# HGRN2 block-score stage: separate key buffer, regrouped level steps, and TensorE matmuls issued in batches behind a named VectorE instruction

A Trainium2 kernel in Tile, reviewed for correctness before it was run.

## The reference

~~~python
import jax, jax.numpy as jnp
from jax import lax
import numpy as np
D_MODEL = 1024
BATCH = 1
SEQ = 1024
DEPTH = 1
D_RG = D_MODEL
RG_BLOCK_W = 256
RG_BLOCKS = D_RG // RG_BLOCK_W
CONV_W = 4
RG_C = 8.0
HG_EXPAND = 128
HG_HEADS = D_MODEL // HG_EXPAND
HG_DK = HG_EXPAND
HG_DV = D_MODEL // HG_HEADS
HG_CHUNK = 32
F_MIN = 1e-30
D_FF = 4 * D_MODEL
NORM_EPS = 1e-6
SPLIT_SIZES = (D_RG, D_RG, HG_HEADS * HG_DK, HG_HEADS * HG_DK, HG_HEADS * HG_DV, HG_HEADS * HG_DV, D_MODEL, D_MODEL)
D_IN = sum(SPLIT_SIZES)
SPLIT_POINTS = tuple(np.cumsum(SPLIT_SIZES)[:-1].tolist())
kernel_name = 'hybrid_rglru_hgrn2_gated_trunk'
def rms_norm(x, gain):
    xf = x.astype(jnp.float32)
    y = xf * lax.rsqrt(jnp.mean(xf * xf, axis=-1, keepdims=True) + NORM_EPS)
    return (y * gain.astype(jnp.float32)).astype(x.dtype)
def causal_depthwise_conv(x, w, b):
    y = lax.conv_general_dilated(
        x, w[:, None, :].astype(x.dtype), window_strides=(1,),
        padding=((CONV_W - 1, 0),), dimension_numbers=('NWC', 'WIO', 'NWC'),
        feature_group_count=x.shape[-1])
    return y + b.astype(x.dtype)
def rg_lru(x, w_r, b_r, w_i, b_i, lam):
    B_, S_, _ = x.shape
    xf = x.astype(jnp.float32)
    xb = xf.reshape(B_, S_, RG_BLOCKS, RG_BLOCK_W)
    r = jax.nn.sigmoid(jnp.einsum('bsnj,njk->bsnk', xb, w_r.astype(jnp.float32)).reshape(B_, S_, D_RG) + b_r.astype(jnp.float32))
    i = jax.nn.sigmoid(jnp.einsum('bsnj,njk->bsnk', xb, w_i.astype(jnp.float32)).reshape(B_, S_, D_RG) + b_i.astype(jnp.float32))
    log_a = -RG_C * r * jax.nn.softplus(-lam.astype(jnp.float32))
    a = jnp.exp(log_a)
    u = jnp.sqrt(jnp.maximum(-jnp.expm1(2.0 * log_a), 0.0)) * (i * xf)
    def combine(left, right):
        a1, b1 = left
        a2, b2 = right
        return a1 * a2, a2 * b1 + b2
    _, h = lax.associative_scan(combine, (a, u), axis=1)
    return h.astype(x.dtype)
def hgrn2_chunkwise(q, k, log_f, v):
    B_, S_, H, DK = q.shape
    DV = v.shape[-1]
    n_chunks = S_ // HG_CHUNK
    def to_chunks(t):
        return t.reshape(B_, n_chunks, HG_CHUNK, H, t.shape[-1]).transpose(1, 0, 3, 2, 4)
    causal = jnp.tril(jnp.ones((HG_CHUNK, HG_CHUNK), dtype=bool))
    def step(state, chunk):
        qc, kc, lfc, vc = chunk
        cum = jnp.cumsum(lfc, axis=2)
        o_inter = jnp.einsum('bhtk,bhkv->bhtv', qc * jnp.exp(cum), state)
        rel = cum[:, :, :, None, :] - cum[:, :, None, :, :]
        decay = jnp.where(causal[:, :, None], jnp.exp(jnp.minimum(rel, 0.0)), 0.0)
        scores = jnp.einsum('bhtsk,bhsk->bhts', qc[:, :, :, None, :] * decay, kc)
        o_intra = jnp.einsum('bhts,bhsv->bhtv', scores, vc)
        last = cum[:, :, -1, :]
        k_to_end = kc * jnp.exp(jnp.minimum(last[:, :, None, :] - cum, 0.0))
        state = jnp.exp(last)[..., None] * state + jnp.einsum('bhsk,bhsv->bhkv', k_to_end, vc)
        return state, o_inter + o_intra
    state0 = jnp.zeros((B_, H, DK, DV), jnp.float32)
    _, o = lax.scan(step, state0, (to_chunks(q), to_chunks(k), to_chunks(log_f), to_chunks(v)))
    return o.transpose(1, 0, 3, 2, 4).reshape(B_, S_, H, DV)
def hybrid_mixer(h, lower_bound, w_in, conv_w, conv_b, w_r, b_r, w_i, b_i, lam, hg_norm, w_out):
    B_, S_, _ = h.shape
    proj = h @ w_in
    xa, ga, q, f, v, g, m_a, m_b = jnp.split(proj, SPLIT_POINTS, axis=-1)
    xa = causal_depthwise_conv(xa, conv_w, conv_b)
    y_a = rg_lru(xa, w_r, b_r, w_i, b_i, lam) * jax.nn.gelu(ga)
    qf = jax.nn.silu(q.astype(jnp.float32)).reshape(B_, S_, HG_HEADS, HG_DK)
    zf = f.astype(jnp.float32).reshape(B_, S_, HG_HEADS, HG_DK)
    lb = lower_bound.reshape(HG_HEADS, HG_DK)
    sig = jax.nn.sigmoid(zf)
    f_gate = lb + (1.0 - lb) * sig
    log_f = jnp.log(jnp.maximum(f_gate, F_MIN))
    kf = (1.0 - lb) * jax.nn.sigmoid(-zf)
    vf = v.astype(jnp.float32).reshape(B_, S_, HG_HEADS, HG_DV)
    o = rms_norm(hgrn2_chunkwise(qf, kf, log_f, vf), hg_norm)
    y_b = o.reshape(B_, S_, HG_HEADS * HG_DV).astype(h.dtype) * jax.nn.silu(g)
    y = jax.nn.sigmoid(m_a) * y_a + jax.nn.sigmoid(m_b) * y_b
    return y @ w_out
def setup_inputs(seed: int = 0) -> dict:
    key = jax.random.key(seed)
    ks = jax.random.split(key, 20)
    f32 = jnp.float32
    nrm = lambda k, shape, scale: jax.random.normal(k, shape, f32) * scale
    a_c = jax.random.uniform(ks[10], (DEPTH, D_RG), f32, minval=0.9, maxval=0.999)
    a0 = a_c ** (1.0 / RG_C)
    lam = jnp.log(a0) - jnp.log1p(-a0)
    return {
        'x': jax.random.normal(ks[0], (BATCH, SEQ, D_MODEL), f32),
        'lb_logits': nrm(ks[1], (DEPTH, HG_HEADS * HG_DK), 0.1),
        'norm_mix': 1.0 + nrm(ks[2], (DEPTH, D_MODEL), 0.02),
        'w_in': nrm(ks[3], (DEPTH, D_MODEL, D_IN), D_MODEL ** -0.5),
        'conv_w': nrm(ks[4], (DEPTH, CONV_W, D_RG), CONV_W ** -0.5),
        'conv_b': nrm(ks[5], (DEPTH, D_RG), 0.02),
        'w_r': nrm(ks[6], (DEPTH, RG_BLOCKS, RG_BLOCK_W, RG_BLOCK_W), RG_BLOCK_W ** -0.5),
        'b_r': nrm(ks[7], (DEPTH, D_RG), 0.02),
        'w_i': nrm(ks[8], (DEPTH, RG_BLOCKS, RG_BLOCK_W, RG_BLOCK_W), RG_BLOCK_W ** -0.5),
        'b_i': nrm(ks[9], (DEPTH, D_RG), 0.02),
        'lam': lam,
        'hg_norm': 1.0 + nrm(ks[11], (DEPTH, HG_DV), 0.02),
        'w_out': nrm(ks[12], (DEPTH, D_MODEL, D_MODEL), D_MODEL ** -0.5),
        'norm_mlp': 1.0 + nrm(ks[13], (DEPTH, D_MODEL), 0.02),
        'w_up': nrm(ks[14], (DEPTH, D_MODEL, D_FF), D_MODEL ** -0.5),
        'w_down': nrm(ks[15], (DEPTH, D_FF, D_MODEL), D_FF ** -0.5),
        'norm_final': 1.0 + nrm(ks[16], (D_MODEL,), 0.02),
    }
def reference(x, lb_logits, norm_mix, w_in, conv_w, conv_b, w_r, b_r, w_i, b_i, lam, hg_norm, w_out, norm_mlp, w_up, w_down, norm_final):
    sm = jax.nn.softmax(lb_logits.astype(jnp.float32), axis=0)
    lower_bounds = jnp.clip(jnp.cumsum(sm, axis=0) - sm[0], 0.0, 1.0)
    for l in range(DEPTH):
        h = rms_norm(x, norm_mix[l])
        x = x + hybrid_mixer(h, lower_bounds[l], w_in[l], conv_w[l], conv_b[l], w_r[l], b_r[l],
                             w_i[l], b_i[l], lam[l], hg_norm[l], w_out[l])
        h = rms_norm(x, norm_mlp[l])
        x = x + jnp.square(jax.nn.relu(h @ w_up[l])) @ w_down[l]
    return rms_norm(x, norm_final)
_drawn_inputs = setup_inputs
def setup_inputs(seed=0):
    import zlib
    import numpy as np
    out = dict(_drawn_inputs(seed))
    spreads = {}
    factors = {'norm_mix': 4.769,
     'b_r': 49.143,
     'b_i': 40.889,
     'hg_norm': 21.941,
     'norm_mlp': 13.672,
     'norm_final': 8.175,
     'conv_b': 4.785}
    for name, (base, spread) in spreads.items():
        noise = np.random.default_rng([zlib.crc32(name.encode()), seed]).standard_normal(out[name].shape)
        drawn = base * np.exp(spread * noise) if base else spread * noise
        out[name] = __import__('jax').numpy.asarray(drawn.astype(out[name].dtype))
    for name, factor in factors.items():
        out[name] = (out[name] * factor).astype(out[name].dtype)
    return out
~~~

## The kernel before

This version passed the check below.

Parts that the change does not touch are left out, as marked.

~~~python
from contextlib import ExitStack
import numpy as np
import concourse.bass as bass
import concourse.tile as tile
from concourse import mybir
from concourse._compat import with_exitstack
from concourse.masks import make_identity
F32 = mybir.dt.float32
F32R = mybir.dt.float32r
U8 = mybir.dt.uint8
AF = mybir.ActivationFunctionType
ALU = mybir.AluOpType
PSUM = bass.MemoryType.PSUM
DRAM = bass.MemoryType.DRAM
P = 128
D = 1024
S = 1024
T = 512
NC = S // T
NPAIR = 4
EPS = 1e-6
F_MIN = 1e-30
GELU_C = 0.7978845608028654
GROUPS = {"xa": 0, "ga": 1, "q": 2, "f": 3, "v": 4, "g": 5, "ma": 6, "mb": 7}
ORDER = ("v", "xa", "q", "f", "rg", "g", "mb", "ga", "ma")
N_PAIR_TILES = 17
MIX_TILES = NPAIR * N_PAIR_TILES
OUT_TILES = 8
QUADS = 16
LEVELS = (2, 8)
PV_LB, PV_CB, PV_BR, PV_BI, PV_LAM, PV_CW, PV_HG = 0, 8, 16, 24, 32, 40, 72
PV_N = 73
@with_exitstack
def trunk(ctx: ExitStack, tc: tile.TileContext, x, wts, mlp, pv, gains, mask_f, mask_u, out):
    nc = tc.nc
    V, A, G, PE = nc.vector, nc.scalar, nc.gpsimd, nc.tensor
    const = ctx.enter_context(tc.tile_pool(name="const", bufs=1))
    wp = ctx.enter_context(tc.tile_pool(name="wp", bufs=1))
    ps = ctx.enter_context(tc.tile_pool(name="ps", bufs=1, space=PSUM))
    dram = ctx.enter_context(tc.tile_pool(name="dram", bufs=1, space=DRAM))
    def opened(name, **how):
        cm = tc.tile_pool(name=name, bufs=1, reuse_waits="tile", **how)
        return cm.__enter__(), lambda: cm.__exit__(None, None, None)
    a2y, close_y = opened("a2y")
    a2h, close_h = opened("a2h")
    def bank(tag, name):
        return ps.tile([P, 512], F32, tag=tag, name=name, bufs={"pj": 4, "sc": 2, "hg": 2}[tag])
# ... lines 48 to 51 left out
    ready, made = {}, [0]
    in_order = [True]
    def keep(ins):
        if in_order[0]:
            tc.keep_in_program_order(ins)
    def split(src, h, lo):
        keep(A.copy(h, src))
        keep(V.tensor_tensor(out=lo, in0=src, in1=h.bitcast(F32), op=ALU.subtract))
    def raw_tile(name):
        return wp.tile([P, 1024], F32, tag="raw", name=name, bufs=4)
# ... lines 62 to 65 left out
    def split_w(i, raw):
        h = wp.tile([P, 1024], F32R, tag="w", name=f"wH{i}", bufs=6)
        lo = wp.tile([P, 1024], F32R, tag="w", name=f"wL{i}", bufs=6)
# ... lines 69 to 72 left out
    def fill_w(n):
        while made[0] < min(n, len(seq)):
            i = seq[made[0]]
            raw = raws.pop(0) if raws else load_w(i)
            ready[made[0]] = split_w(i, raw)
            made[0] += 1
# ... lines 79 to 85 left out
    def mm3(o, ah, al, bh, bl, first, last, goes_on=False):
        how = {"skip_group_check": True} if goes_on else {}
        PE.matmul(o, ah, bh, start=first, stop=False, **how)
        PE.matmul(o, ah, bl, start=False, stop=False, **how)
        PE.matmul(o, al, bh, start=False, stop=last, **how)
    ident = const.tile([P, P], F32, tag="ident", name="ident")
    make_identity(nc, ident)
    pvt = const.tile([P, PV_N], F32, tag="pvt", name="pvt")
    eps_t = const.tile([P, 1], F32, tag="eps", name="eps_t")
    G.memset(eps_t, EPS)
    mhalf = const.tile([P, 8], F32, tag="mhalf", name="mhalf")
    G.memset(mhalf, -0.5)
    def gain_tile(i):
        g = const.tile([P, D], F32, tag="gain", name=f"gain{i}", bufs=1)
        nc.scalar.dma_start(g, gains[i : i + 1, :].to_broadcast([P, D]))
        return g
    def norm_rows(xt, xn, gain, name):
        r = const.tile([P, 1], F32, tag="rstd", name=f"rstd_{name}", bufs=4)
# ... lines 104 to 107 left out
    def transposed(xn, dst, tt, name):
        for h in range(2):
            pt = bank("hg", f"xT_{name}_{h}")
            for k in range(4):
                PE.transpose(pt[:, k * P : (k + 1) * P], xn[:, (4 * h + k) * P : (4 * h + k + 1) * P], ident)
            cut = slice(tt * P, (tt + 1) * P)
            split(pt.rearrange("p (k t) -> p k t", k=4), dst[0][h][:, :, cut], dst[1][h][:, :, cut])
    def a2_set(pool, name):
        return [
            [pool.tile([P, 4, T], F32R, tag="a2", name=f"{name}{q}{h}", bufs=4) for h in range(2)] for q in ("H", "L")
# ... lines 118 to 120 left out
    xt_cm = tc.tile_pool(name="xt", bufs=2)
    xt_pool = xt_cm.__enter__()
    def tile_x(name):
        return xt_pool.tile([P, D], F32, tag="xt", name=name)
    x2d = [dram.tile([P, D], F32, tag=f"x2_{t}", name=f"x2_{t}") for t in range(8)]
    gain0 = []
    mix = tc.tile_pool(name="mix", bufs=1)
    m = mix.__enter__()
    def mt(tag, name, shape=(P, T), dt=F32, bufs=1):
        return m.tile(list(shape), dt, tag=tag, name=name, bufs=bufs)
    mf = mt("mf", "mf", (P, 32))
    mu = mt("mu", "mu", (P, 7, 8, 32), U8)
    def small_inputs():
        nc.sync.dma_start(pvt, pv)
        nc.sync.dma_start(mf, mask_f)
        mu32 = mt("kT", "mu32", (P, 4, P)).rearrange("p a b -> p (a b)")[:, : 7 * 32]
        mu32 = mu32.rearrange("p (i b t) -> p i b t", i=7, b=1)
        nc.sync.dma_start(mu32, mask_u)
        return mu32
    par = const.tile([P, 8, 8], F32, tag="par", name="par")
    lbl = pvt[:, PV_LB : PV_LB + 8]
    lam = pvt[:, PV_LAM : PV_LAM + 8]
    lb, omlb, sp4 = par[:, 0, :], par[:, 1, :], par[:, 2, :]
    t3, t4, t5, t6 = (par[:, i, :] for i in range(3, 7))
    def parameters():
        tc.keep_in_program_order(V.tensor_tensor(out=t3, in0=lbl, in1=lbl, op=ALU.max))
        V.tensor_tensor(out=t3, in0=lbl, in1=t3, op=ALU.subtract)
        A.activation(t4, t3, AF.Sigmoid, scale=-1.0)
        A.activation(t3, t3, AF.Sigmoid)
        V.reciprocal(t4, t4)
        V.tensor_tensor(out=t3, in0=t3, in1=t4, op=ALU.mult)
        V.reciprocal(t4, t3)
        V.tensor_tensor(out=t3, in0=t3, in1=t4, op=ALU.mult)
        V.tensor_tensor(out=lb, in0=t3, in1=t3, op=ALU.subtract)
        V.tensor_scalar(lb, lb, 0.0, 1.0, op0=ALU.max, op1=ALU.min)
        V.tensor_scalar(omlb, lb, -1.0, 1.0, op0=ALU.mult, op1=ALU.add)
        V.tensor_scalar(t3, lam, -1.0, None, op0=ALU.mult)
        V.tensor_tensor(out=t4, in0=t3, in1=lam, op=ALU.min)
        A.activation(t4, t4, AF.Sigmoid)
        V.tensor_scalar(t5, t4, -1.0, 2.0, op0=ALU.mult, op1=ALU.add)
        V.reciprocal(t5, t5)
        V.tensor_tensor(out=t4, in0=t4, in1=t5, op=ALU.mult)
        V.tensor_tensor(out=t5, in0=t4, in1=t4, op=ALU.mult)
        V.tensor_scalar(t6, t5, 1.0 / 17, 1.0 / 15, op0=ALU.mult, op1=ALU.add)
        for n in (13, 11, 9, 7, 5, 3, 1):
            V.tensor_tensor(out=t6, in0=t6, in1=t5, op=ALU.mult)
            V.tensor_scalar(t6, t6, 1.0 / n, None, op0=ALU.add)
        V.tensor_tensor(out=t6, in0=t6, in1=t4, op=ALU.mult)
        V.tensor_scalar(t3, t3, 0.0, None, op0=ALU.max)
        V.scalar_tensor_tensor(t3, t6, 2.0, t3, op0=ALU.mult, op1=ALU.add)
        V.tensor_scalar(sp4, t3, 4.0, None, op0=ALU.mult)
    xcar = const.tile([P, 8, 3], F32, tag="xcar", name="xcar")
    G.memset(xcar, 0.0)
    hcar = const.tile([P, 8], F32, tag="hcar", name="hcar")
    G.memset(hcar, 0.0)
    scar = mt("scar", "scar", (P, 8, P))
    scT = mt("scT", "scT", (P, 8, P))
    G.memset(scT, 0.0)
    hT = []
    X_TAGS = ("g1", "g2", "on", "xc")
    def first_norm(c):
        dst = a2_set(a2h, f"hT{c}")
        xts = []
        for tt in range(4):
            r = c * 4 + tt
            xt = mt(X_TAGS[tt], f"x{r}", (P, D)) if c == 0 else tile_x(f"x{r}")
            nc.sync.dma_start(xt, x[r * P : (r + 1) * P, :])
            xts.append(xt)
# ... lines 189 to 193 left out
        def rows(tt):
            xns[tt] = mt("f" if tt % 2 == 0 else "tmp", f"xn{c}{tt}", (P, D))
            norm_rows(xts[tt], xns[tt], gain0[0], f"x{c}{tt}")
        def weights(n):
# ... lines 198 to 211 left out
    def project(c, name):
        pp = [bank("pj", f"pj_{name}_{s}") for s in range(2)]
        for half in range(2):
            wh, wl = next_w()
# ... lines 216 to 221 left out
    def project_v(c, name):
        v = mt("v", f"v_{name}", (P, 4, 256))
        w = [next_w(), next_w()]
        for tt in range(4):
            pp = bank("pj", f"pv_{name}_{tt}")
            for k in range(8):
                hh, hl = kt(hT[c], k)
# ... lines 229 to 231 left out
                mm3(pp[:, :256], hh[:, cut], hl[:, cut], wh[:, cols], wl[:, cols], k == 0, k == 7)
            A.copy(v[:, tt, :], pp[:, :256])
        return v
    def conv(c, p, pp):
        xc = mt("xc", f"xc{c}{p}", (P, 2, T))
        for s in range(2):
            u = 2 * p + s
            xp = mt("xp", f"xp{c}{u}", (P, T + 16), bufs=2)
            V.tensor_copy(xp[:, 0:3], xcar[:, u, :])
            A.copy(xp[:, 3 : T + 3], pp[s])
            A.activation(
                xc[:, s, :],
# ... lines 244 to 263 left out
    def rg_lru(c, p, xc, xh, xl):
        wh, wl = next_w()
        hs = mt("h", f"h{c}{p}", (P, 2, T))
        for s in range(2):
            u = 2 * p + s
            pr, pi = bank("pj", f"pr{c}{u}"), bank("pj", f"pi{c}{u}")
            for o, k0 in ((pr, 0), (pi, 2)):
                for k in range(2):
                    cols = slice((k0 + k) * 256 + s * P, (k0 + k) * 256 + (s + 1) * P)
                    mm3(o, wh[:, cols], wl[:, cols], xh[:, k, :], xl[:, k, :], k == 0, k == 1)
            w = mt("rw", f"rw{c}{u}")
            A.activation(w, pr, AF.Sigmoid, bias=pvt[:, PV_BR + u : PV_BR + u + 1])
            A.activation(w, w, AF.Tanh, scale=sp4[:, u : u + 1])
            ig = mt("ri", f"ri{c}{u}")
            A.activation(ig, pi, AF.Sigmoid, bias=pvt[:, PV_BI + u : PV_BI + u + 1])
            V.tensor_scalar(w, w, 0.0, None, op0=ALU.max)
            rec = mt("rr", f"rr{c}{u}")
            V.tensor_scalar(rec, w, 1.0, None, op0=ALU.add)
            V.reciprocal(rec, rec)
            A.activation(w, w, AF.Sqrt)
            V.tensor_tensor(out=ig, in0=ig, in1=xc[:, s, :], op=ALU.mult)
            V.scalar_tensor_tensor(w, w, 2.0, rec, op0=ALU.mult, op1=ALU.mult)
            V.tensor_tensor(out=ig, in0=ig, in1=w, op=ALU.mult)
            V.tensor_scalar(rec, rec, 2.0, -1.0, op0=ALU.mult, op1=ALU.add)
            h = hs[:, s, :]
            V.tensor_tensor_scan(h, rec, ig, hcar[:, u : u + 1], op0=ALU.mult, op1=ALU.add)
            if c + 1 < NC:
                G.tensor_copy(hcar[:, u : u + 1], h[:, T - 1 : T])
        return hs
    def q_of(c, p, pp):
        q1 = mt("q1", f"q1{c}{p}", (P, 1792))[:, 0:1536].rearrange("p (a b) -> p a b", b=3)
        sg = mt("tmp", f"sq{c}{p}", (P, 2, T))
        r2 = lambda a: a.rearrange("p (a b) -> p a b", b=2)
        for s in range(2):
            b = slice(256 * s, 256 * s + 256)
            A.activation(sg[:, s, :], pp[s], AF.Sigmoid)
            V.tensor_tensor(out=q1[:, b, 0:2], in0=r2(sg[:, s, :]), in1=r2(pp[s]), op=ALU.mult)
        return q1
    def f_of(c, p, pp):
        ff = mt("f", f"f{c}{p}", (P, 2 * T))
        kk = mt("kk", f"kk{c}{p}", (P, 2 * T))
        for s in range(2):
            u = 2 * p + s
            f, k = ff[:, s * T : (s + 1) * T], kk[:, s * T : (s + 1) * T]
            A.activation(f, pp[s], AF.Sigmoid)
            A.activation(k, pp[s], AF.Sigmoid, scale=-1.0)
            V.tensor_scalar(f, f, omlb[:, u : u + 1], lb[:, u : u + 1], op0=ALU.mult, op1=ALU.add)
            V.tensor_scalar(k, k, omlb[:, u : u + 1], None, op0=ALU.mult)
        V.tensor_scalar(ff, ff, F_MIN, 1.0, op0=ALU.max, op1=ALU.min)
        return ff, kk
    def hgrn(c, p, q1, f, kk, v):
        nm = f"{c}{p}"
        mul = lambda o, a, b: V.tensor_tensor(out=o, in0=a, in1=b, op=ALU.mult)
        mul(q1[:, :, 2], q1[:, :, 1], f[:, 1::2])
        dd = mt("dd", f"dd{nm}", (P, 8, 32))
        def blocks(rhs, name):
            pt = bank("sc", f"sc{name}_{nm}")[:, : 8 * 48].rearrange("p (n t) -> p n t", n=8)
            for n in range(8):
                for b in range(4):
                    k = 4 * n + b
                    PE.matmul(
                        pt[32 * b : 32 * b + 32, n, :], kk[:, 32 * k : 32 * k + 32], rhs(k), start=True, stop=True
                    )
            return pt
        pt = blocks(lambda k: q1[:, 16 * k : 16 * k + 16, :], "1").rearrange("p n (a b) -> p n a b", b=3)
        d2 = dd.rearrange("p n (a b) -> p n a b", b=2)
        mf2 = mf.rearrange("p (a b) -> p a b", b=2).unsqueeze(1)
        mul(d2, pt[:, :, :, 0:2], mf2.to_broadcast([P, 8, 16, 2]))
        V.copy_predicated(dd[:, :, 1::2], mu[:, 0, :, 1::2], pt[:, :, :, 2])
        seg = mt("seg", f"seg{nm}", (P, 1536))
        f4 = f.rearrange("p (a b c) -> p a b c", b=4, c=2)
        qa = mt("qa", f"qa{nm}", (P, 1792)).rearrange("p (a b c) -> p a b c", b=7, c=2)
        mul(
            qa[:, :, 0:4, :],
            q1.rearrange("p (a b) c -> p a b c", b=4)[:, :, :, 0:3:2],
            f4[:, :, :, 0:1].to_broadcast([P, 128, 4, 2]),
        )
        mul(kk[:, 0::2], kk[:, 0::2], f[:, 1::2])
        t4 = seg[:, 0:512]
        mul(t4, f[:, 0::2], f[:, 1::2])
        qb = mt("q1", f"qb{nm}", (P, 1792)).rearrange("p (a b) -> p a b", b=56)
        off = 512
        def take(n):
            nonlocal off
            off += n
            return seg[:, off - n : off]
        for li, cw in enumerate(LEVELS):
            g = 256 // cw
            t4 = t4.rearrange("p (a b) -> p a b", b=4)
            q4 = qa if li == 0 else qb.rearrange("p a (b c) -> p a b c", c=cw)
            mul(q4[:, :, 5, :], q4[:, :, 3, :], t4[:, :, 2:3].to_broadcast([P, g, cw]))
            mul(q4[:, :, 4:7:2, :], q4[:, :, 2:6:3, :], t4[:, :, 1:2].unsqueeze(3).to_broadcast([P, g, 2, cw]))
            pt = blocks(lambda k: q4[:, k * g // 32 : (k + 1) * g // 32, 1:7, :], str(cw))
            pt = pt.rearrange("p n (a x) -> p (n a) x", x=6 * cw)
            dg = dd.rearrange("p n (a x) -> p (n a) x", x=4 * cw)
            for d, a in ((1, 0), (2, 3), (3, 5)):
                w = (4 - d) * cw
                m_ = mu[:, 3 * li + d, :, :].rearrange("p n (a x) -> p (n a) x", x=4 * cw)
                V.copy_predicated(dg[:, :, d * cw :], m_[:, :, d * cw :], pt[:, :, a * cw : a * cw + w])
            after = take(3 * g).rearrange("p (a b) -> p a b", b=3)
            before = take(2 * g).rearrange("p (a b) -> p a b", b=2)
            mul(before[:, :, 0], t4[:, :, 0], t4[:, :, 1])
            mul(after[:, :, 1], t4[:, :, 2], t4[:, :, 3])
            G.tensor_scalar(after[:, :, 2], t4[:, :, 3], 1.0, 0.0, op0=ALU.mult, op1=ALU.add)
            mul(before[:, :, 1], before[:, :, 0], t4[:, :, 2])
            mul(after[:, :, 0], t4[:, :, 1], after[:, :, 1])
            k4 = kk.rearrange("p (a b c) -> p a b c", b=4, c=cw)
            mul(k4[:, :, 0:3, :], k4[:, :, 0:3, :], after.unsqueeze(3).to_broadcast([P, g, 3, cw]))
            if li == 0:
                o4 = qb[:, :, 0:32].rearrange("p a (b x) -> p a b x", b=4)
                i4 = lambda j: qa[:, :, j, :].rearrange("p (a b) c -> p a b c", b=4)
                A.copy(o4[:, :, :, 0:2], i4(0))
                for j in range(1, 4):
                    m_ = t4[:, :, 0] if j == 1 else before[:, :, j - 2]
                    m_ = m_.rearrange("p (a b) -> p a b", b=4).unsqueeze(3).to_broadcast([P, 32, 4, 2])
                    mul(o4[:, :, :, 2 * j : 2 * j + 2], i4(j), m_)
            else:
                mul(q4[:, :, 1, :], q4[:, :, 1, :], t4[:, :, 0:1].to_broadcast([P, g, cw]))
                mul(q4[:, :, 2:4, :], q4[:, :, 2:4, :], before.unsqueeze(3).to_broadcast([P, g, 2, cw]))
            nxt = take(g)
            mul(nxt, before[:, :, 0], after[:, :, 1])
            t4 = nxt
        tc_ = t4
        qv = qb[:, :, 0:32]
        for b in range(4):
            G.tensor_scalar(
                scT[32 * b : 32 * b + 32, :, 32 * b : 32 * b + 32],
                dd[32 * b : 32 * b + 32, :, :],
                1.0,
                0.0,
                op0=ALU.mult,
                op1=ALU.add,
            )
        pt = bank("sc", f"sc32_{nm}")[:, :256].rearrange("p (n t) -> p n t", n=8)
        for n in range(8):
            for b in (0, 2):
                k = 4 * n + b
                PE.matmul(
                    pt[32 * b : 32 * b + 32, n, :],
                    kk[:, 32 * k : 32 * k + 32],
                    qb[:, k + 1, 0:32],
                    start=True,
                    stop=True,
                )
        for b in (0, 2):
            A.copy(scT[32 * b : 32 * b + 32, :, 32 * b + 32 : 32 * b + 64], pt[32 * b : 32 * b + 32, :, :])
        q8 = qv.rearrange("p (a e) c -> p a e c", e=2)
        k8 = kk.rearrange("p (a e c) -> p a e c", e=2, c=32)
        t8 = tc_.rearrange("p (a e) -> p a e", e=2)
        mul(q8[:, :, 1, :], q8[:, :, 1, :], t8[:, :, 0:1].to_broadcast([P, 16, 32]))
        mul(k8[:, :, 0, :], k8[:, :, 0, :], t8[:, :, 1:2].to_broadcast([P, 16, 32]))
        t64 = take(16)
        mul(t64, tc_[:, 0::2], tc_[:, 1::2])
        pt = bank("sc", f"sc64_{nm}").rearrange("p (n t) -> p n t", n=8)
        for n in range(8):
            PE.matmul(
                pt[0:64, n, :], kk[:, P * n : P * n + 64], qb[:, 4 * n + 2 : 4 * n + 4, 0:32], start=True, stop=True
            )
        A.copy(scT[0:64, :, 64:128], pt[0:64, :, :])
        q16 = qv.rearrange("p (a e d) c -> p a e d c", e=2, d=2)
        k16 = kk.rearrange("p (a e c) -> p a e c", e=2, c=64)
        t16 = t64.rearrange("p (a e) -> p a e", e=2)
        mul(k16[:, :, 0, :], k16[:, :, 0, :], t16[:, :, 1:2].to_broadcast([P, 8, 64]))
        qf = mt("qa", f"qf{nm}", (P, 1792))[:, 0:1024]
        qf5 = qf.rearrange("p (a b c d) -> p a b c d", b=2, c=2, d=32)
        A.copy(qf5[:, :, 0, :, :], q16[:, :, 0, :, :])
        mul(
            qf5[:, :, 1, :, :],
            q16[:, :, 1, :, :],
            t16[:, :, 0:1].unsqueeze(3).to_broadcast([P, 8, 2, 32]),
        )
        t128 = take(8)
        mul(t128, t64[:, 0::2], t64[:, 1::2])
        on = mt("on", f"on{nm}", (P, 8, P))
        ssq = mt("hssq", f"hssq{nm}", (P, 16), bufs=2)[:, 0:8]
        nkv = 3 if c + 1 == NC else 4
        pos = []
        for s in range(2):
            u = 2 * p + s
            pk = bank("hg", f"pk{c}{u}")
            for n in range(nkv):
                PE.transpose(pk[:, n * P : (n + 1) * P], kk[:, s * T + n * P : s * T + (n + 1) * P], ident)
            kT = mt("kT", f"kT{c}{u}", (P, 4, P))
            A.copy(kT[:, :nkv, :], pk[:, : nkv * P].rearrange("p (n k) -> p n k", n=nkv))
            pkv = bank("hg", f"pkv{c}{u}")
            vn = lambda n: v[:, n, s * P : (s + 1) * P]
            for n in range(nkv):
                PE.matmul(pkv[:, n * P : (n + 1) * P], kT[:, n, :], vn(n), start=True, stop=True)
            sn = mt("sn", f"sn{c}{u}", (P, 3, P))
            state = lambda n: scar[:, u, :] if n in (0, 4) else sn[:, n - 1, :]
            po = bank("hg", f"po{c}{u}")
            for n in range(4):
                only = c == 0 and n == 0
                on_ps = po[:, n * P : (n + 1) * P]
                PE.matmul(on_ps, scT[:, 4 * s + n, :], vn(n), start=True, stop=only)
                if not only:
                    at = s * T + n * P
                    PE.matmul(on_ps, qf[:, at : at + P], state(n), start=False, stop=True)
                if n < nkv:
                    kv = pkv[:, n * P : (n + 1) * P]
                    if only:
                        V.tensor_copy(state(1), kv)
                    else:
                        V.scalar_tensor_tensor(
                            state(n + 1), state(n), t128[:, 4 * s + n : 4 * s + n + 1], kv, op0=ALU.mult, op1=ALU.add
                        )
            for n in range(4):
                A.activation(
                    on[:, 4 * s + n, :], po[:, n * P : (n + 1) * P], AF.Square, accum_out=ssq[:, 4 * s + n : 4 * s + n + 1]
                )
            A.copy(on[:, 4 * s : 4 * s + 4, :], po.rearrange("p (n d) -> p n d", n=4))
        V.tensor_scalar(ssq, ssq, 1.0 / P, EPS, op0=ALU.mult, op1=ALU.add)
        rs = mt("hrs", f"hrs{nm}", (P, 8), bufs=2)
        G.tensor_tensor(out=rs, in0=ssq, in1=mhalf, op=ALU.pow)
        mul(on, on, rs.unsqueeze(2).to_broadcast([P, 8, P]))
        return on
    def gates(c, p, h, on, dst):
# ... lines 481 to 490 left out
        pa = project(c, f"ga{c}{p}")
        g1 = mt("g1", f"g1{c}{p}", (P, 2, T))
        t = mt("tmp", f"gel{c}{p}", (P, 2, T))
        for s in range(2):
            A.activation(t[:, s, :], pa[s], AF.Square)
            A.copy(g1[:, s, :], pa[s])
        V.tensor_scalar(t, t, 0.044715, 1.0, op0=ALU.mult, op1=ALU.add)
        V.tensor_tensor(out=t, in0=t, in1=g1, op=ALU.mult)
        A.activation(t, t, AF.Tanh, scale=GELU_C)
        V.scalar_tensor_tensor(g1, t, 1.0, g1, op0=ALU.add, op1=ALU.mult)
        pm = project(c, f"ma{c}{p}")
        for s in range(2):
            pt = bank("hg", f"poT{c}{p}{s}")
            for n in range(4):
                PE.transpose(pt[:, n * P : (n + 1) * P], on[:, 4 * s + n, :], ident)
            V.scalar_tensor_tensor(
                g2[:, s, :], pt, pvt[:, PV_HG : PV_HG + 1], g2[:, s, :], op0=ALU.mult, op1=ALU.mult
            )
        t = mt("tmp", f"sma{c}{p}", (P, 2, T))
        for s in range(2):
            A.activation(t[:, s, :], pm[s], AF.Sigmoid)
        V.scalar_tensor_tensor(g1, g1, 0.5, h, op0=ALU.mult, op1=ALU.mult)
        for s in range(2):
            V.tensor_tensor(out=t[:, s, :], in0=g1[:, s, :], in1=t[:, s, :], op=ALU.mult)
            V.tensor_tensor(out=t[:, s, :], in0=t[:, s, :], in1=g2[:, s, :], op=ALU.add)
            split(t[:, s, :], *kt(dst, 2 * p + s))
    def out_proj(c, ys, res, done, between=lambda: None):
        for hf in range(2):
            pp = [bank("pj", f"po{c}{hf}{tt}") for tt in range(4)]
            for j in range(4):
                wh, wl = next_w()
# ... lines 522 to 534 left out
    def res0(tt, hf):
        xs = xt_pool.tile([P, 512], F32, tag="xs", name=f"xs{tt}{hf}", bufs=2)
# ... lines 537 to 540 left out
    for c in range(NC):
        if c == 0:
            first_norm(0)
            mu32 = small_inputs()
        else:
            out_proj(0, ys, res0, done0, lambda: first_norm(1))
        ys = a2_set(a2y, f"y{c}")
        for p in range(NPAIR):
            v = project_v(c, f"{c}{p}")
            px = project(c, f"xa{c}{p}")
            if c == 0 and p == 0:
                parameters()
                tc.keep_in_program_order(V.tensor_copy(mu, mu32.to_broadcast([P, 7, 8, 32])))
            xc3 = conv(c, p, px)
            q1 = q_of(c, p, project(c, f"q{c}{p}"))
            f, kk = f_of(c, p, project(c, f"f{c}{p}"))
            with tc.high_priority(300):
                h = rg_lru(c, p, *xc3)
            on = hgrn(c, p, q1, f, kk, v)
            gates(c, p, h, on, ys)
    mix.__exit__(None, None, None)
    xt_cm.__exit__(None, None, None)
    close_h()
    PLAN = (
# ... lines 565 to 567 left out
    BANK = {"X": "pj", "Y": "sc", "Z": "hg"}
# ... lines 569 to 574 left out
    pad.tile([P, 56], F32, tag="pad", name="pad")
    h2p = [opened(f"h2{i}", side="right") for i in range(4)]
    HOME = {"T4": 0, "B22": 0, "T3": 0, "B21": 1, "n2": 2, "t1": 2, "B11": 3}
    n2p, close_n2 = opened("n2")
    gain1 = gain_tile(1)
    hop = {
        o: [h2p[HOME[o]][0].tile([P, 4, T], F32R, tag=o + q, name=f"h2{o}{q}") for q in ("H", "L")]
# ... lines 582 to 584 left out
    def second_norm(tt, half):
        cut = slice(tt * P, (tt + 1) * P)
        b = braw[tt, half] = n2p.tile([P, 2, T], F32, tag=f"b{half}", name=f"braw{tt}{half}", bufs=2 - half)
        t = tt + 4 * half
        xn = n2p.tile([P, D], F32, tag="xn", name=f"xn_h{t}", bufs=2)
        if half == 0:
            xs = n2p.tile([P, D], F32, tag="x2a", name=f"x2a{t}")
            nc.sync.dma_start(xs, x2d[t])
        else:
            xs = x2s[tt]
        norm_rows(xs, xn, gain1, f"h{t}")
        def op_split(src, o):
            split(src.rearrange("p (k t) -> p k t", k=4), hop[o][0][:, :, cut], hop[o][1][:, :, cut])
        for h in range(2):
            pt = bank("hg", f"xT_h{t}_{h}")
            for k in range(4):
                PE.transpose(pt[:, k * P : (k + 1) * P], xn[:, (4 * h + k) * P : (4 * h + k + 1) * P], ident)
            A.copy(b[:, h, :], pt)
            if (half, h) != (1, 0):
                op_split(b[:, h, :], {(0, 0): "B11", (0, 1): "B21", (1, 1): "B22"}[half, h])
# ... lines 605 to 609 left out
    for part in range(2):
        tts = (2 * part, 2 * part + 1)
        for tt in tts:
            x2s[tt] = n2p.tile([P, D], F32, tag="x2", name=f"x2s{tt}", bufs=2)
            nc.sync.dma_start(x2s[tt], x[(4 + tt) * P : (5 + tt) * P, :])
            second_norm(tt, 0)
        for hf in range(2):
            pp = {tt: bank("pj", f"po1{hf}{tt}") for tt in tts}
            for j in range(4):
                wh, wl = next_w()
# ... lines 620 to 640 left out
    def quad_steps(i, pools, raws=raw_tile):
        ops = ops_w[i] = {}
        s = []
        def sums():
            ra, rb = (r.rearrange("p (a b) -> p a b", a=2) for r in raw_q[i])
            a11, a21, a12, a22 = ra[:, 0, :], ra[:, 1, :], rb[:, 0, :], rb[:, 1, :]
# ... lines 647 to 652 left out
        def single():
            t = pools[0].tile([P, 2, 512], F32R, tag="w1", name=f"wA11{i}", bufs=2)
            split(raw_q[i][0][:, 0:512], t[:, 0, :], t[:, 1, :])
            ops["A11"] = (t[:, 0, :], t[:, 1, :])
        def pair(src, names):
            def go():
                h, lo = (pools[1].tile([P, 1024], F32R, tag="w", name=f"w{names[0]}{i}{q}", bufs=6) for q in "HL")
                split(src(), h, lo)
                for j, o in enumerate(names):
                    cols = slice(j * 512, (j + 1) * 512)
                    ops[o] = (h[:, cols], lo[:, cols])
            return go
        return {
            "sums": sums,
            "a": single,
            "b": pair(lambda: s[0], ("s1", "s2")),
            "c": pair(lambda: s[1], ("s3", "s4")),
            "d": pair(lambda: raw_q[i][1], ("A12", "A22")),
        }
    ust, close_ust = opened("ust")
    up, close_up = opened("up")
    U_GROUPS = (("B11", "B21"), ("B22",), ("t1", "T4"), ("n2", "T3"))
    u_d = {
        (q, g): dram.tile([P, 2 * len(g) * T], F32, tag=f"u{q}{g[0]}", name=f"u{q}{g[0]}")
# ... lines 677 to 681 left out
    def u_tile(pool, q, g, many):
        t = pool.tile([P, 2, len(g), T], F32R, tag=f"u{len(g)}", name=f"u{q}{g[0]}", bufs=many[len(g) - 1])
        u_ops[q].update({o: (t[:, 0, j, :], t[:, 1, j, :]) for j, o in enumerate(g)})
        return t
    def hidden(q, step):
        bk, wo, ho = PLAN[step]
        first = (q, bk) not in bank_of
        if first:
            bank_of[q, bk] = bank(BANK[bk], f"u{bk}{q}")
        if q not in b_of:
            b_of[q] = up.tile([P, 4, T], F32, tag="b", name=f"b{q}", bufs=2)
# ... lines 693 to 698 left out
        if step < 3:
            e_of[q, step] = up.tile([P, T], F32, tag="e", name=f"e{step}_{q}", bufs=4)
            A.copy(e_of[q, step], o)
        elif step < 6:
            at, e = {3: (0, 0), 4: (2, 1), 5: (3, 2)}[step]
            V.tensor_tensor(out=b[:, at, :], in0=o, in1=e_of.pop((q, e)), op=ALU.add)
            A.activation(b[:, at, :], b[:, at, :], AF.Relu, scale=-1.0 if at == 2 else 1.0)
            A.activation(b[:, at, :], b[:, at, :], AF.Square)
        else:
            A.activation(b[:, 1, :], o, AF.Relu, scale=-1.0)
            A.activation(b[:, 1, :], b[:, 1, :], AF.Square)
# ... lines 710 to 722 left out
    for q in (0, 1):
# ... lines 724 to 726 left out
        if q == 0:
            work[0]["sums"]()
        work[q]["d"]()
        hidden(q, 0)
        hidden(q, 3)
    work[0]["b"]()
    for q in range(QUADS):
        n = q + 1 if q + 1 < QUADS else QUADS + QUADS - 2
        if n > 1:
            work[n] = quad_steps(n, (w1p, wp))
        for step in range(7):
            if q < 2 and step in (0, 3):
                if q == 0 and step == 3:
                    work[0]["c"]()
                    work[1]["sums"]()
                continue
            hidden(q, step)
            if q == 0:
                if step > 4:
                    work[1]["b" if step == 5 else "c"]()
                continue
            if step == 1:
                load_quad(n)
            for k in {2: ("sums", "a", "b"), 5: ("c",), 6: ("d",)}.get(step, ()):
                work[n][k]()
        if q < QUADS - 1:
# ... lines 753 to 755 left out
    late_u, close_late_u = opened("late_u", side="right")
    hidden_ops(QUADS - 1, late_u, (2, 5), True)
    close_up()
    acc0, close_acc0 = opened("acc0", side="right")
# ... lines 760 to 763 left out
    x2 = [(acc0, acc1)[t // 4].tile([P, D], F32, tag="acc", name=f"acc{t}", bufs=4) for t in range(8)]
    def raw_late(name):
        return late_raw.tile([P, 1024], F32, tag="raw", name=name, bufs=4)
# ... lines 767 to 775 left out
    with tc.high_priority(160):
        load_quad(QUADS + order[1], raw_late)
        w_late = work[QUADS + order[1]] = quad_steps(QUADS + order[1], side[1][0], raw_late)
        for k in ("sums", "a", "b", "c", "d"):
            w_late[k]()
    for t in (0, 4, 1, 5, 2, 6, 3, 7):
        nc.scalar.dma_start(x2[t], x2d[t])
    gain2 = gain_tile(2)
    ADDS = (
# ... lines 785 to 788 left out
    def finish(t, hf, whole):
        cols = slice(hf * 512, (hf + 1) * 512)
        if t not in ssqs:
            ssqs[t] = const.tile([P, 2], F32, tag="ossq", name=f"ossq{t}", bufs=8)
# ... lines 793 to 795 left out
        if whole:
# ... lines 797 to 799 left out
            for h in range(2):
# ... lines 801 to 804 left out
                nc.sync.dma_start(out[t * P : (t + 1) * P, cols], x2[t][:, cols])
    for kb in range(n_kb):
        last = kb + 1 == n_kb
        qs = order[2 * kb : 2 * kb + 2]
        for half in range(2):
            pairs = (2 * half, 2 * half + 1)
            banks = {}
            if half == 1 and not last:
                nq = [QUADS + v for v in order[2 * kb + 2 : 2 * kb + 4]]
                for i in range(2):
                    load_quad(nq[i], raw_of[i])
                    work[nq[i]] = quad_steps(nq[i], side[i][0], raw_of[i])
            alone = last and half == 1
            for step, (bk, wo, uo), prs in [
                (i, plan, prs) for prs in ([(pr,) for pr in pairs] if alone else [pairs]) for i, plan in enumerate(PLAN)
            ]:
                first = (bk, prs[0]) not in banks
                for i, q in enumerate(qs):
                    wh, wl = ops_w[QUADS + q][wo]
                    uh, ul = u_ops[q][uo]
                    for pr in prs:
                        if first and i == 0:
                            banks[bk, pr] = bank(BANK[bk], f"d{bk}{kb}{pr}")
                        cut = slice(pr * P, (pr + 1) * P)
                        mm3(banks[bk, pr], uh[:, cut], ul[:, cut], wh, wl, first and i == 0, i == 1, not first)
# ... lines 830 to 835 left out
                if half == 1 and not last:
                    for i, k in {0: ((0, "sums"), (0, "a")), 2: ((0, "b"),), 3: ((1, "sums"), (1, "a")), 4: ((1, "b"),), 5: ((0, "c"),), 6: ((0, "d"), (1, "c"), (1, "d"))}.get(step, ()):
                        work[nq[i]][k]()
            if half == 1 and not last:
                for i in range(2):
                    load_u(order[2 * kb + 2 + i], *side[i][1:])
    for close in (close_acc1, close_late_raw, close_late_w1, close_late_w, close_acc0, close_late_u, close_pad, close_ust, close_w1):
        close()
# ... lines 844 to 847 left out
def _weights(w_in, w_r, w_i, w_out):
    tiles = []
    win = _pairs(w_in)
    for p in range(NPAIR):
        for name in ORDER:
            if name == "rg":
                r = np.concatenate([w_r[p].reshape(2, P, 256), w_i[p].reshape(2, P, 256)])
                tiles.append(r.transpose(1, 0, 2).reshape(1, P, 1024))
            else:
                tiles.append(win[GROUPS[name] * 4 + p])
    wo = w_out.reshape(4, 2, P, 2, 512).transpose(3, 0, 2, 1, 4)
# ... lines 859 to 868 left out
def _masks():
    s = (np.arange(P) % 32)[:, None]
    t = np.arange(32)[None, :]
    mu = np.zeros((P, 7, 1, 32), np.float32)
    mu[:, 0, 0, :] = (t % 2 == 1) & (s == t - 1)
    for i, c in enumerate(LEVELS):
        for d in (1, 2, 3):
            mu[:, 3 * i + d, 0, :] = (s // (4 * c) == t // (4 * c)) & (s // c == t // c - d)
    return (s == t).astype(np.float32), mu
def kernel(
    x, lb_logits, norm_mix, w_in, conv_w, conv_b, w_r, b_r, w_i, b_i, lam, hg_norm, w_out, norm_mlp, w_up, w_down,
    norm_final,
):
    import concourse.bacc as _bacc
    from concourse.bass_utils import run_bass_kernel_spmd as _run
    asf = lambda a: np.asarray(a)
    wts = _weights(asf(w_in)[0], asf(w_r)[0], asf(w_i)[0], asf(w_out)[0])
    rows = [asf(lb_logits)[0], asf(conv_b)[0], asf(b_r)[0], asf(b_i)[0], asf(lam)[0]] + [asf(conv_w)[0, j] for j in range(4)]
# ... lines 887 to 898 left out
    args = [nc.dram_tensor(n, a.shape, mybir.dt.from_np(a.dtype), kind="ExternalInput").ap() for n, a in arrays.items()]
    o = nc.dram_tensor("y_out", (S, D), F32, kind="ExternalOutput").ap()
# ... lines 901 to 905 left out
~~~

## The change

The chunk-local scores of the HGRN2 branch are built from many small TensorE matmuls interleaved with VectorE rescaling of the keys and queries in place. This version keeps the decayed keys in a new tile `kb` and writes the 64-wide operands straight into `kk` and `qf`, so the "1" and "2" blocks, and likewise the 32-wide and 64-wide blocks, no longer have an in-place update between them to wait for. The "1" and "2" blocks are then issued as one batch, as are the 32-wide and 64-wide blocks. NoSync edges from each matmul to the last VectorE multiply that prepares the batch (`together`) hold the batch together.

~~~diff
--- before.py
+++ after.py
@@ -310,81 +310,105 @@
             V.tensor_scalar(f, f, omlb[:, u : u + 1], lb[:, u : u + 1], op0=ALU.mult, op1=ALU.add)
             V.tensor_scalar(k, k, omlb[:, u : u + 1], None, op0=ALU.mult)
         V.tensor_scalar(ff, ff, F_MIN, 1.0, op0=ALU.max, op1=ALU.min)
         return ff, kk
+    def together(ins, behind):
+        no_sync = mybir.DependencyInfo(mybir.DependencyClass.NoSync, mybir.DependencyReason.DATA)
+        tc.add_manual_dep(ins.ins, behind.ins.name, no_sync, reason="together")
     def hgrn(c, p, q1, f, kk, v):
         nm = f"{c}{p}"
         mul = lambda o, a, b: V.tensor_tensor(out=o, in0=a, in1=b, op=ALU.mult)
-        mul(q1[:, :, 2], q1[:, :, 1], f[:, 1::2])
         dd = mt("dd", f"dd{nm}", (P, 8, 32))
-        def blocks(rhs, name):
-            pt = bank("sc", f"sc{name}_{nm}")[:, : 8 * 48].rearrange("p (n t) -> p n t", n=8)
+        def blocks(k_, rhs, name, behind, tag="sc"):
+            pt = bank(tag, f"sc{name}_{nm}")[:, : 8 * 48].rearrange("p (n t) -> p n t", n=8)
             for n in range(8):
                 for b in range(4):
                     k = 4 * n + b
-                    PE.matmul(
-                        pt[32 * b : 32 * b + 32, n, :], kk[:, 32 * k : 32 * k + 32], rhs(k), start=True, stop=True
+                    together(
+                        PE.matmul(
+                            pt[32 * b : 32 * b + 32, n, :], k_[:, 32 * k : 32 * k + 32], rhs(k), start=True, stop=True
+                        ),
+                        behind,
                     )
             return pt
-        pt = blocks(lambda k: q1[:, 16 * k : 16 * k + 16, :], "1").rearrange("p n (a b) -> p n a b", b=3)
-        d2 = dd.rearrange("p n (a b) -> p n a b", b=2)
-        mf2 = mf.rearrange("p (a b) -> p a b", b=2).unsqueeze(1)
-        mul(d2, pt[:, :, :, 0:2], mf2.to_broadcast([P, 8, 16, 2]))
-        V.copy_predicated(dd[:, :, 1::2], mu[:, 0, :, 1::2], pt[:, :, :, 2])
+        def own_block(pt):
+            pt = pt.rearrange("p n (a b) -> p n a b", b=3)
+            d2 = dd.rearrange("p n (a b) -> p n a b", b=2)
+            mf2 = mf.rearrange("p (a b) -> p a b", b=2).unsqueeze(1)
+            mul(d2, pt[:, :, :, 0:2], mf2.to_broadcast([P, 8, 16, 2]))
+            V.copy_predicated(dd[:, :, 1::2], mu[:, 0, :, 1::2], pt[:, :, :, 2])
+        def level_blocks(li, cw, pt):
+            pt = pt.rearrange("p n (a x) -> p (n a) x", x=6 * cw)
+            dg = dd.rearrange("p n (a x) -> p (n a) x", x=4 * cw)
+            for d, a in ((1, 0), (2, 3), (3, 5)):
+                w = (4 - d) * cw
+                m_ = mu[:, 3 * li + d, :, :].rearrange("p n (a x) -> p (n a) x", x=4 * cw)
+                V.copy_predicated(dg[:, :, d * cw :], m_[:, :, d * cw :], pt[:, :, a * cw : a * cw + w])
+        mul(q1[:, :, 2], q1[:, :, 1], f[:, 1::2])
         seg = mt("seg", f"seg{nm}", (P, 1536))
         f4 = f.rearrange("p (a b c) -> p a b c", b=4, c=2)
         qa = mt("qa", f"qa{nm}", (P, 1792)).rearrange("p (a b c) -> p a b c", b=7, c=2)
         mul(
             qa[:, :, 0:4, :],
             q1.rearrange("p (a b) c -> p a b c", b=4)[:, :, :, 0:3:2],
             f4[:, :, :, 0:1].to_broadcast([P, 128, 4, 2]),
         )
-        mul(kk[:, 0::2], kk[:, 0::2], f[:, 1::2])
+        kb = mt("kb", f"kb{nm}", (P, 2 * T))
+        A.copy(kb[:, 1::2], kk[:, 1::2])
+        mul(kb[:, 0::2], kk[:, 0::2], f[:, 1::2])
         t4 = seg[:, 0:512]
         mul(t4, f[:, 0::2], f[:, 1::2])
         qb = mt("q1", f"qb{nm}", (P, 1792)).rearrange("p (a b) -> p a b", b=56)
         off = 512
         def take(n):
             nonlocal off
             off += n
             return seg[:, off - n : off]
-        for li, cw in enumerate(LEVELS):
-            g = 256 // cw
-            t4 = t4.rearrange("p (a b) -> p a b", b=4)
-            q4 = qa if li == 0 else qb.rearrange("p a (b c) -> p a b c", c=cw)
-            mul(q4[:, :, 5, :], q4[:, :, 3, :], t4[:, :, 2:3].to_broadcast([P, g, cw]))
-            mul(q4[:, :, 4:7:2, :], q4[:, :, 2:6:3, :], t4[:, :, 1:2].unsqueeze(3).to_broadcast([P, g, 2, cw]))
-            pt = blocks(lambda k: q4[:, k * g // 32 : (k + 1) * g // 32, 1:7, :], str(cw))
-            pt = pt.rearrange("p n (a x) -> p (n a) x", x=6 * cw)
-            dg = dd.rearrange("p n (a x) -> p (n a) x", x=4 * cw)
-            for d, a in ((1, 0), (2, 3), (3, 5)):
-                w = (4 - d) * cw
-                m_ = mu[:, 3 * li + d, :, :].rearrange("p n (a x) -> p (n a) x", x=4 * cw)
-                V.copy_predicated(dg[:, :, d * cw :], m_[:, :, d * cw :], pt[:, :, a * cw : a * cw + w])
+        def sums(t4, g):
             after = take(3 * g).rearrange("p (a b) -> p a b", b=3)
             before = take(2 * g).rearrange("p (a b) -> p a b", b=2)
             mul(before[:, :, 0], t4[:, :, 0], t4[:, :, 1])
             mul(after[:, :, 1], t4[:, :, 2], t4[:, :, 3])
             G.tensor_scalar(after[:, :, 2], t4[:, :, 3], 1.0, 0.0, op0=ALU.mult, op1=ALU.add)
             mul(before[:, :, 1], before[:, :, 0], t4[:, :, 2])
             mul(after[:, :, 0], t4[:, :, 1], after[:, :, 1])
-            k4 = kk.rearrange("p (a b c) -> p a b c", b=4, c=cw)
-            mul(k4[:, :, 0:3, :], k4[:, :, 0:3, :], after.unsqueeze(3).to_broadcast([P, g, 3, cw]))
-            if li == 0:
-                o4 = qb[:, :, 0:32].rearrange("p a (b x) -> p a b x", b=4)
-                i4 = lambda j: qa[:, :, j, :].rearrange("p (a b) c -> p a b c", b=4)
-                A.copy(o4[:, :, :, 0:2], i4(0))
-                for j in range(1, 4):
-                    m_ = t4[:, :, 0] if j == 1 else before[:, :, j - 2]
-                    m_ = m_.rearrange("p (a b) -> p a b", b=4).unsqueeze(3).to_broadcast([P, 32, 4, 2])
-                    mul(o4[:, :, :, 2 * j : 2 * j + 2], i4(j), m_)
-            else:
-                mul(q4[:, :, 1, :], q4[:, :, 1, :], t4[:, :, 0:1].to_broadcast([P, g, cw]))
-                mul(q4[:, :, 2:4, :], q4[:, :, 2:4, :], before.unsqueeze(3).to_broadcast([P, g, 2, cw]))
-            nxt = take(g)
-            mul(nxt, before[:, :, 0], after[:, :, 1])
-            t4 = nxt
-        tc_ = t4
+            return before, after
+        def level_q(q4, t4, g, cw):
+            mul(q4[:, :, 5, :], q4[:, :, 3, :], t4[:, :, 2:3].to_broadcast([P, g, cw]))
+            return mul(q4[:, :, 4:7:2, :], q4[:, :, 2:6:3, :], t4[:, :, 1:2].unsqueeze(3).to_broadcast([P, g, 2, cw]))
+        c0, c1 = LEVELS
+        g0, g1 = 256 // c0, 256 // c1
+        t4 = t4.rearrange("p (a b) -> p a b", b=4)
+        behind = level_q(qa, t4, g0, c0)
+        pt1 = blocks(kk, lambda k: q1[:, 16 * k : 16 * k + 16, :], "1", behind)
+        pt2 = blocks(kb, lambda k: qa[:, k * g0 // 32 : (k + 1) * g0 // 32, 1:7, :], str(c0), behind)
+        own_block(pt1)
+        level_blocks(0, c0, pt2)
+        before, after = sums(t4, g0)
+        k4 = kb.rearrange("p (a b c) -> p a b c", b=4, c=c0)
+        mul(k4[:, :, 0:3, :], k4[:, :, 0:3, :], after.unsqueeze(3).to_broadcast([P, g0, 3, c0]))
+        o4 = qb[:, :, 0:32].rearrange("p a (b x) -> p a b x", b=4)
+        i4 = lambda j: qa[:, :, j, :].rearrange("p (a b) c -> p a b c", b=4)
+        A.copy(o4[:, :, :, 0:2], i4(0))
+        for j in range(1, 4):
+            m_ = t4[:, :, 0] if j == 1 else before[:, :, j - 2]
+            m_ = m_.rearrange("p (a b) -> p a b", b=4).unsqueeze(3).to_broadcast([P, 32, 4, 2])
+            mul(o4[:, :, :, 2 * j : 2 * j + 2], i4(j), m_)
+        nxt = take(g0)
+        mul(nxt, before[:, :, 0], after[:, :, 1])
+        t4 = nxt.rearrange("p (a b) -> p a b", b=4)
+        q4 = qb.rearrange("p a (b c) -> p a b c", c=c1)
+        behind = level_q(q4, t4, g1, c1)
+        pt8 = blocks(kb, lambda k: q4[:, k * g1 // 32 : (k + 1) * g1 // 32, 1:7, :], str(c1), behind)
+        level_blocks(1, c1, pt8)
+        before, after = sums(t4, g1)
+        k4 = kb.rearrange("p (a b c) -> p a b c", b=4, c=c1)
+        mul(k4[:, :, 0:3, :], k4[:, :, 0:3, :], after.unsqueeze(3).to_broadcast([P, g1, 3, c1]))
+        kc = kb
+        mul(q4[:, :, 1, :], q4[:, :, 1, :], t4[:, :, 0:1].to_broadcast([P, g1, c1]))
+        mul(q4[:, :, 2:4, :], q4[:, :, 2:4, :], before.unsqueeze(3).to_broadcast([P, g1, 2, c1]))
+        tc_ = take(g1)
+        mul(tc_, before[:, :, 0], after[:, :, 1])
         qv = qb[:, :, 0:32]
         for b in range(4):
             G.tensor_scalar(
                 scT[32 * b : 32 * b + 32, :, 32 * b : 32 * b + 32],
@@ -393,46 +417,47 @@
                 0.0,
                 op0=ALU.mult,
                 op1=ALU.add,
             )
+        q8 = qv.rearrange("p (a e) c -> p a e c", e=2)
+        pairs = lambda k: k.rearrange("p (a e c) -> p a e c", e=2, c=32)
+        t8 = tc_.rearrange("p (a e) -> p a e", e=2)
+        qf = mt("qa", f"qf{nm}", (P, 1792))[:, 0:1024]
+        A.copy(pairs(kk)[:, :, 1, :], pairs(kc)[:, :, 1, :])
+        A.copy(pairs(qf)[:, :, 0, :], q8[:, :, 0, :])
+        mul(pairs(kk)[:, :, 0, :], pairs(kc)[:, :, 0, :], t8[:, :, 1:2].to_broadcast([P, 16, 32]))
+        behind = mul(pairs(qf)[:, :, 1, :], q8[:, :, 1, :], t8[:, :, 0:1].to_broadcast([P, 16, 32]))
         pt = bank("sc", f"sc32_{nm}")[:, :256].rearrange("p (n t) -> p n t", n=8)
         for n in range(8):
             for b in (0, 2):
                 k = 4 * n + b
+                together(
+                    PE.matmul(
+                        pt[32 * b : 32 * b + 32, n, :],
+                        kc[:, 32 * k : 32 * k + 32],
+                        qb[:, k + 1, 0:32],
+                        start=True,
+                        stop=True,
+                    ),
+                    behind,
+                )
+        pt64 = bank("sc", f"sc64_{nm}").rearrange("p (n t) -> p n t", n=8)
+        for n in range(8):
+            together(
                 PE.matmul(
-                    pt[32 * b : 32 * b + 32, n, :],
-                    kk[:, 32 * k : 32 * k + 32],
-                    qb[:, k + 1, 0:32],
-                    start=True,
-                    stop=True,
-                )
+                    pt64[0:64, n, :], kk[:, P * n : P * n + 64], qf[:, P * n + 64 : P * n + P], start=True, stop=True
+                ),
+                behind,
+            )
         for b in (0, 2):
             A.copy(scT[32 * b : 32 * b + 32, :, 32 * b + 32 : 32 * b + 64], pt[32 * b : 32 * b + 32, :, :])
-        q8 = qv.rearrange("p (a e) c -> p a e c", e=2)
-        k8 = kk.rearrange("p (a e c) -> p a e c", e=2, c=32)
-        t8 = tc_.rearrange("p (a e) -> p a e", e=2)
-        mul(q8[:, :, 1, :], q8[:, :, 1, :], t8[:, :, 0:1].to_broadcast([P, 16, 32]))
-        mul(k8[:, :, 0, :], k8[:, :, 0, :], t8[:, :, 1:2].to_broadcast([P, 16, 32]))
+        A.copy(scT[0:64, :, 64:128], pt64[0:64, :, :])
         t64 = take(16)
         mul(t64, tc_[:, 0::2], tc_[:, 1::2])
-        pt = bank("sc", f"sc64_{nm}").rearrange("p (n t) -> p n t", n=8)
-        for n in range(8):
-            PE.matmul(
-                pt[0:64, n, :], kk[:, P * n : P * n + 64], qb[:, 4 * n + 2 : 4 * n + 4, 0:32], start=True, stop=True
-            )
-        A.copy(scT[0:64, :, 64:128], pt[0:64, :, :])
-        q16 = qv.rearrange("p (a e d) c -> p a e d c", e=2, d=2)
-        k16 = kk.rearrange("p (a e c) -> p a e c", e=2, c=64)
+        halves = lambda k: k.rearrange("p (a e c) -> p a e c", e=2, c=64)
         t16 = t64.rearrange("p (a e) -> p a e", e=2)
-        mul(k16[:, :, 0, :], k16[:, :, 0, :], t16[:, :, 1:2].to_broadcast([P, 8, 64]))
-        qf = mt("qa", f"qf{nm}", (P, 1792))[:, 0:1024]
-        qf5 = qf.rearrange("p (a b c d) -> p a b c d", b=2, c=2, d=32)
-        A.copy(qf5[:, :, 0, :, :], q16[:, :, 0, :, :])
-        mul(
-            qf5[:, :, 1, :, :],
-            q16[:, :, 1, :, :],
-            t16[:, :, 0:1].unsqueeze(3).to_broadcast([P, 8, 2, 32]),
-        )
+        mul(halves(kk)[:, :, 0, :], halves(kk)[:, :, 0, :], t16[:, :, 1:2].to_broadcast([P, 8, 64]))
+        mul(halves(qf)[:, :, 1, :], halves(qf)[:, :, 1, :], t16[:, :, 0:1].to_broadcast([P, 8, 64]))
         t128 = take(8)
         mul(t128, t64[:, 0::2], t64[:, 1::2])
         on = mt("on", f"on{nm}", (P, 8, P))
         ssq = mt("hssq", f"hssq{nm}", (P, 16), bufs=2)[:, 0:8]
~~~

## The check

The check is the build for the chip, then a run in the instruction-level simulator with its race detector on. The run must end, and the outputs must be finite and agree with the reference within bounds. The ways it can end:

A. it passes
B. a data race: two accesses to the same memory (SBUF, PSUM or DRAM) that nothing orders, a PSUM bank conflict among them
C. a semaphore race: a wait that different increments can meet, or an increment or clear that is not ordered with a wait and can change what the wait sees
D. deadlock or hang: instructions wait on each other for ever, whether the build finds the cycle, the simulator stops, or the run times out
E. NaN or inf turns up in an output or on the way
F. wrong values: finite, but they differ from the reference by more than the check allows
G. a read of memory that was never written or still holds another tile's data, or an access out of bounds
H. the build refuses the kernel: no space, an operand or instruction that the hardware rules do not allow, or a check of the builder such as low-precision accumulation
I. the chip stops the program with an error

## The review, before the run

**SBUF space.** `kb = mt("kb", ..., (P, 2 * T))` adds 4 KiB per partition to `mix`.
- Outside `mix`: `const` is about 6 KiB, `wp` 16+24, `a2y` and `a2h` 32 each, `xt` 12.
- The visible `mix` tags come to about 81 KiB. Two assumed 4 KiB tiles for `xh` and `xl` bring that to 89.
- The total is about 211 KiB before and 215 KiB after, which exceeds the 208 KiB left after the default descriptor scratch.
- The passing version already has a larger phase later: `const`, `wp` 40, `a2y` 32, seven `hop` operands at 16 each (112) and `n2` at 32, about 222 KiB. The configured limit must therefore be near 224 KiB, and 215 fits. Left-out lines could hide more tags.

**The manual edges.** `together` adds a NoSync edge from a matmul to `behind`.
- The pt2, pt8 and pt64 matmuls also have a true data dependency on that same instruction (`qa` rows 4 and 6, `qb` rows 4 and 6, odd blocks of `qf`). If the NoSync edge replaced the synchronising one, TensorE would read rows still being written. An added edge should leave the tracked dependency standing.
- The pt1 and sc32 matmuls read nothing `behind` writes, so for them the edge only sets order.
- Every edge points to an earlier instruction in the trace, so no cycle arises. The call matches the documented argument order, and `mul` and `level_q` return the instruction.

**PSUM.** Tag `sc` has two banks.
- pt1 and pt2 take both, and their matmuls need no result of either.
- `own_block` and `level_blocks(0, ...)` release them, then pt8 takes one. The sc32 and sc64 tiles take the two slots in turn, and the `scT` copies release them. At most two are live.
- VectorE reads pt1 while TensorE may write pt2, in another bank. Repeated `start=True` in one bank is harmless because each of these is a single matmul.

**Keys.**
- `kb` is fully written: odd columns by `A.copy(kb[:, 1::2], kk[:, 1::2])`, even columns by the multiply with `f[:, 1::2]`.
- "1" still reads untouched `kk`. "2", "8" and sc32 read `kb` at the stages where the old code read the updated `kk`.
- `kk` is then rewritten whole: odd 32-blocks copied from `kc`, even ones multiplied by `t8[:, :, 1:2]`. sc64 reads that, then `halves(kk)` applies `t16`. The products match the old order.
- The rewrite must wait for the "1" matmuls, a tracked write-after-read.

**Queries.**
- `qb` is no longer changed by the 32-wide step. `qf` gets even blocks copied and odd blocks times `t8[:, :, 0:1]`.
- `qf[:, P * n + 64 : P * n + P]` is blocks 4n+2 and 4n+3, the old right-hand side, with 64 columns matching `pt64[0:64, n, :]`. The second half then takes `t16`, as before.

**Slot reuse.** `qf` takes the `qa` slot after the pt2 matmuls and the `o4` reads, all earlier in the trace. `qb` takes `q1`'s slot after the "1" matmuls, also earlier. `kb` has one slot, and the next pair waits for the sc32 reads and the `kk` rewrite.

**Indices.**
- `take` runs 512 → 896 → 1152 → 1280 at the first level, 1376 → 1440 → 1472 at the second, then 1488 and 1496, within 1536.
- g0 = 128 and g1 = 32. Each right-hand side has 48 columns: 16·3, 4·6·2, 1·6·8.
- All seven rows of `qa` and `qb` are written before `1:7` is read. `dd` is fully written by the first multiply of `own_block` before any predicated copy.

**Numerics.** The same fp32 factors apply in the same order; the new steps are fp32 copies. No new source of NaN or drift was found.

**Least trusted:** `tc.add_manual_dep(...)` between engines on pairs that already have a data dependency, then the 4 KiB of `kb`.

A 82%, B 5%, C 1%, D 3%, E 0.5%, F 2%, G 1%, H 5%, I 0.5%.

Forecast: A.

## The result

The version passed the check. It also gave the right result on a Trainium2 chip.

## Which parts matter

Each of these was run through the same check:

- the change without its part at lines 397 to 434 (from `pt = bank("sc", f"sc32_{nm}")[:, :256].rearrange("p (n t) -> p n t", n`) of the kernel before: gave wrong values ("output 0 (1, 1024, 1024): relative error 2.729e-01 (under 2e-2 is asked for); farthest at (0, 704, 816): -10.432842254638672 for 28.262893676757812")

## Why

The only run with a part left out shows that the second half of the change has to come with the first. The first half of the change moves the level factors from `kk` into `kb`. With lines 397 to 434 of the kernel before put back, the 32-wide matmuls read `kk[:, 32 * k : 32 * k + 32]` again, and those are no longer the keys they need.

If the additions just above line 397 go as well, `kk` never receives the level factors. The 32-wide and 64-wide scores and the transposes into `kT` then all use keys without those factors. If those additions stay, the even 32-blocks of `kk` already carry `t8` when the 32-wide matmuls read them, and the old code multiplies by `t8` again. Either way the keys are wrong, which fits the finite, wrong values of the one run (relative error 2.729e-01).

**Keys.**
- `kb` is whole: `A.copy(kb[:, 1::2], kk[:, 1::2])` writes the odd columns and `mul(kb[:, 0::2], kk[:, 0::2], f[:, 1::2])` the even ones. Without the copy, half of `kb` would be unwritten (not run).
- "1" reads untouched `kk`. "2", "8" and the 32-wide block read `kb` (`kc = kb`), at the stage where the old code read the updated `kk`.
- `kk` is then rewritten whole: odd blocks by `A.copy(pairs(kk)[:, :, 1, :], pairs(kc)[:, :, 1, :])`, even blocks by the multiply with `t8[:, :, 1:2]`. Tile tracks the wait of these writes for the "1" matmuls that read `kk`.

**Queries.**
- `qb` no longer takes the `t8` factor, so no `t8` update in place has to wait for the 32-wide matmuls that read `qb[:, k + 1, 0:32]`.
- The 64-wide matmuls need the factor and take it from `qf[:, P * n + 64 : P * n + P]`. Reading `qb` there would lose `t8` on block 4n+3 (not run).
- The two `t16` multiplies through `halves` come after the 64-wide matmuls in the code, so write-after-read tracking keeps them behind. Written earlier, they would put `t16` into the 64-wide scores (not run).

**The edges.**
- Each `together` names an instruction already written. The first `behind` writes `qa` rows from `qa` and `t4`. The second writes `qb` rows from `qb` and `t4`. The last one writes odd blocks of `qf` from `qb` and `tc_`. None reads a result of the batch it holds back, and neither the build nor the run found a cycle.
- "2", "8" and the 64-wide matmuls also read what `behind` writes. The passing run, with the race detector on, shows that these reads are still ordered after those writes with the NoSync edge added.

**PSUM.** `sc` has two banks. `pt1` and `pt2` fill both, and `pt8` takes a bank once the reader of the tile in it, `own_block` or `level_blocks(0, c0, pt2)`, is done. The 32-wide and 64-wide tiles are again two. No batch needs a third bank.

**Scratch.** The `take` calls end at 1496 of the 1536 columns of `seg`.

**Not settled.**
- No run leaves out the `together` edges alone, so what they do to the schedule or the time is not known.
- The build accepted the extra 4 KiB of `kb`, but no number for the remaining room is shown.
- Whether other parts could go without harm is not run.

## On a chip

This version also gave the right result on a Trainium2 chip, so the pass was borne out there. The check counts an unordered PSUM bank conflict as a data race, and this matters on the chip: the Trainium skill's "PSUM — Partial Sum Buffer" page says that two engines in the same bank and quadrant at once raise an error and can return wrong data. Here the tiles of each batch lie in separate banks, which rests on the code.

## The review in hindsight

The forecast was right. The deciding step was the paragraph on keys, which followed each block to its operand: "1" on untouched `kk`, "2", "8" and sc32 on `kb`, and then "`kk` is then rewritten whole". The run with lines 397 to 434 put back fits this pairing: with the old second half the values were wrong. The count of the `sc` banks and the check that every edge points backward spoke against a deadlock, and none occurred.

The place named least trusted was `tc.add_manual_dep(...)`. The pass closes that doubt, but no run isolates it.

The SBUF argument reached the right end by comparing with a later, larger phase of the version that had passed. Its totals included assumed tile sizes, and the review said so.

## What to carry to other kernels

When an in-place chain is split over two buffers, list for every reader which buffer it takes and which factors that buffer holds at that point. A later reader left on the old buffer needs that buffer to hold the factors it expects: here the new first half with the old 32-wide and 64-wide code gave finite, wrong values. For a manual ordering edge, check that the instruction named is already written, that it does not depend, even indirectly, on a result of the group it holds back, and that the group needs no more PSUM slots than its tag has.
